# A change to a kernel

A Trainium2 kernel in raw Bass. Each change is traced through the code before it is run; then its result is given, and at the end why.

## The inputs

From the reference program:

~~~python
D_MODEL = 1024
BATCH = 1
SEQ = 256
DEPTH = 1
A_HEADS = 8
A_HEAD_DIM = 64
A_WIDTH = A_HEADS * A_HEAD_DIM
MOBA_BLOCK = 256
MOBA_TOPK = 3
MOBA_QCHUNK = 128
M_HEADS = 4
M_HEAD_DIM = 128
M_WIDTH = M_HEADS * M_HEAD_DIM
M_CONV = 4
M_CHUNK = 64
N_EXPERTS = 32
TOP_K = 4
D_FF = 1024
SWIGLU_LIMIT = 7.0
SWIGLU_ALPHA = 1.702
MOE_BLOCK = 256
ROPE_THETA = 10000.0
EPS = 1e-6
NEG = -1e30
IN_SIZES = (A_WIDTH, A_WIDTH, A_WIDTH, M_WIDTH, M_WIDTH, M_WIDTH, M_WIDTH, M_HEADS, M_HEADS, D_MODEL, D_MODEL)
IN_SPLITS = tuple(sum(IN_SIZES[:i + 1]) for i in range(len(IN_SIZES) - 1))
IN_COLS = sum(IN_SIZES)
kernel_name = 'hybrid_moba_mlstm_moe_block'
_drawn_inputs = setup_inputs
def setup_inputs(seed: int = 0) -> dict:
    key = jax.random.key(seed)
    ks = jax.random.split(key, 18)
    f32 = jnp.float32
    L = DEPTH
    def nrm(k, shape, scale):
        return jax.random.normal(k, shape, f32) * scale
    return {
        'x': nrm(ks[0], (BATCH, SEQ, D_MODEL), 1.0),
        'norm_mix_w': 1.0 + nrm(ks[1], (L, D_MODEL), 0.02),
        'w_in': nrm(ks[2], (L, D_MODEL, IN_COLS), D_MODEL ** -0.5),
        'm_conv_w': nrm(ks[3], (L, M_CONV, 2 * M_WIDTH), M_CONV ** -0.5),
        'm_conv_b': nrm(ks[4], (L, 2 * M_WIDTH), 0.01),
        'm_gate_bias': jnp.concatenate([nrm(ks[5], (L, M_HEADS), 0.1),
                                        3.0 + 3.0 * jax.random.uniform(ks[6], (L, M_HEADS), f32)], axis=-1),
        'm_head_norm_w': 1.0 + nrm(ks[7], (L, M_WIDTH), 0.02),
        'w_branch': nrm(ks[8], (L, A_WIDTH + M_WIDTH, D_MODEL), A_WIDTH ** -0.5),
        'w_out': nrm(ks[9], (L, D_MODEL, D_MODEL), D_MODEL ** -0.5),
        'norm_ffn_w': 1.0 + nrm(ks[10], (L, D_MODEL), 0.02),
        'w_router': nrm(ks[11], (L, D_MODEL, N_EXPERTS), D_MODEL ** -0.5),
        'b_router': nrm(ks[12], (L, N_EXPERTS), 0.01),
        'w_mlp1': nrm(ks[13], (L, N_EXPERTS, D_MODEL, 2 * D_FF), D_MODEL ** -0.5),
        'b_mlp1': nrm(ks[14], (L, N_EXPERTS, 2 * D_FF), 0.01),
        'w_mlp2': nrm(ks[15], (L, N_EXPERTS, D_FF, D_MODEL), D_FF ** -0.5),
        'b_mlp2': nrm(ks[16], (L, N_EXPERTS, D_MODEL), 0.01),
        'norm_final_w': 1.0 + nrm(ks[17], (D_MODEL,), 0.02),
    }
def setup_inputs(seed=0):
    import zlib
    import numpy as np
    out = dict(_drawn_inputs(seed))
    spreads = {}
    factors = {'m_conv_b': 3.531,
     'm_head_norm_w': 2.82,
     'b_mlp1': 8.0,
     'b_mlp2': 8.0,
     'norm_final_w': 2.869}
    for name, (base, spread) in spreads.items():
        noise = np.random.default_rng([zlib.crc32(name.encode()), seed]).standard_normal(out[name].shape)
        drawn = base * np.exp(spread * noise) if base else spread * noise
        out[name] = __import__('jax').numpy.asarray(drawn.astype(out[name].dtype))
    for name, factor in factors.items():
        out[name] = (out[name] * factor).astype(out[name].dtype)
    return out
~~~

## The kernel

This version passes the check below. Parts that the changes do not touch are left out, as marked.

~~~python
from contextlib import ExitStack
import numpy as np
import concourse.bass as bass
from concourse import mybir
F32 = mybir.dt.float32
F32R = mybir.dt.float32r
BF16 = mybir.dt.bfloat16
I32 = mybir.dt.int32
ALU = mybir.AluOpType
ACT = mybir.ActivationFunctionType
AX = mybir.AxisListType.X
P = 128
S = 256
TT = S // P
D = 1024
KB = D // P
AH, ADH = 8, 64
MH, MDH = 4, 128
AW = AH * ADH
MW = MH * MDH
CONV = 4
E = 32
TOPK = 4
FF = 1024
C = 64
NR = S // C
# ... lines 27 to 29 left out
PIECES = 3
EPS = 1e-6
NEG = -1e30
N = 512
# ... lines 34 to 38 left out
SLOT = 2 * FF
RING = 12
HALF = SLOT // N
Q_BRANCH = 2 * len(SLICES)
Q_OUT = Q_BRANCH + 4
Q_MOE = Q_OUT + 4
ITEMS = E + S * TOPK // C
PER_EXPERT = 12
assert RING == PER_EXPERT
MIX_RING = 7
HI_RING = 4
SLOTS = [(q + MIX_RING - 1) % MIX_RING for q in range(Q_MOE - 1)] + [MIX_RING]
SLOTS += list(range(MIX_RING + 1, RING)) + SLOTS[Q_BRANCH:Q_MOE]
assert sorted(SLOTS[Q_MOE:]) == list(range(RING))
PAIRS = [SLOTS[Q_MOE + k] for k in range(0, PER_EXPERT, 2)]
assert all(SLOTS[Q_MOE + 2 * i + 1] == at + 1 for i, at in enumerate(PAIRS))
ROWS = 4
# ... lines 56 to 77 left out
def slot_of(q):
    return SLOTS[q]
def build(nc, x, norm_mix_w, w_in, m_conv_w, m_conv_b, m_gate_bias, m_head_norm_w, w_branch, w_out,
          norm_ffn_w, w_router, b_router, w_mlp1, b_mlp1, w_mlp2, b_mlp2, norm_final_w, table, out):
    with ExitStack() as ctx:
        def sb(name, shape, dt=F32):
            return ctx.enter_context(nc.sbuf_tensor(name, shape, dt))
        def sem(name):
            return ctx.enter_context(nc.semaphore(name))
        base = -(-nc.sbuf_base // 32) * 32
        ring = sb("ring", [P, RING, SLOT])
# ... lines 89 to 101 stand in the diff
        wgate = sb("wgate", [P, KB, 2 * MH])
# ... lines 103 to 120 stand in the diff
        sgm = sb("sgm", [P, TT, D])
        hm_at = -(-nc.sbuf_base // 32) * 32
# ... lines 123 to 132 stand in the diff
        sg = sga[:, :, :].rearrange("p t (a s) -> p (t a) s", s=S)
        dg = smo[:, :, :].rearrange("p t (a s) -> p (t a) s", s=P)
# ... lines 135 to 144 stand in the diff
        ylo = (yalo, ymlo)
        ohi = [nc.alloc_sbuf_tensor_at(f"out_hi{j}", [P, 2, D], F32R, offset=at)
               for j, at in enumerate((gr_at, qk_at, mqk_at, vaug_at))]
        mg = sga
        mhi = [nc.alloc_sbuf_tensor_at(f"merged_hi{t}", [P, KB, P], F32R, offset=at)
               for t, at in enumerate((xhi_at + 4 * 4 * S, pre_at + 4 * 4 * S))]
        mlo = [nc.alloc_sbuf_tensor_at(f"merged_lo{t}", [P, KB, P], F32R, offset=at)
               for t, at in enumerate((xhi_at, pre_at))]
# ... lines 153 to 157 left out
        first_item = sb("first_item", [1, E + 2], I32)
        item_expert = sb("item_expert", [1, ITEMS + 1], I32)
        item_sum = sb("item_sum", [1, ITEMS + 1])
        b1p = sb("b1p", [PIECES * E, 2 * FF], BF16)
        row_of = sb("row_of", [PIECES * E, C], BF16)
        y_at = -(-nc.sbuf_base // 32) * 32
        y_room = sb("y_room", [P, 2, N])
        y_hi = nc.alloc_sbuf_tensor_at("moe_y_hi", [P, N], F32R, offset=y_at)
        y_lo = nc.alloc_sbuf_tensor_at("moe_y_lo", [P, N], F32R, offset=y_at + 4 * N)
# ... lines 167 to 173 stand in the diff
        xg = moe2[:, 3 * N:4 * N]
        lin = moe[:, 2 * N:3 * N]
        actv = moe[:, 3 * N:4 * N]
        sig = moe2[:, 0:N]
        actT = moe2[:, N:2 * N].rearrange("p (j c) -> p j c", j=4)
        oneh = hm[:, :, 0, 0:C]
        gated = hm[:, :, 1, :]
        gatedT = smo[:, 0, 0:S]
        B = [ctx.enter_context(nc.psum_tensor(f"bank{i}", [P, N], F32)) for i in range(8)]
        s_wffn = sem("norm_ffn_w_in")
# ... lines 184 to 189 stand in the diff
        s_gate = sem("w_gate_in")
        mlo_ready = sem("merged_lo")
        yhi_ready = sem("mixer_y_hi_ready")
        xh_even, xh_odd, xlow = sem("x_hi_even"), sem("x_hi_odd"), sem("x_lo")
        sumsq, meansq, root, rstd = sem("sumsq"), sem("meansq"), sem("root"), sem("rstd")
# ... lines 195 to 209 left out
        p_turned, pT_ready, apv, yaT_ready = sem("p_turned"), sem("pT_ready"), sem("a_pv"), sem("yaT_ready")
        ym_turned, ymT_ready = sem("ym_turned"), sem("ymT_ready")
        branched, gated_br, merged = sem("branched"), sem("gated_branch"), sem("merged")
        mg_turned, mgT_ready, mixed, resid = sem("merged_turned"), sem("mergedT_ready"), sem("mixed"), sem("resid")
        logits_done, router = sem("logits_done"), sem("router")
        rexp = sem("router_exp")
        opened, gated_zero, yw_zero, b2_in, lgT_ready = (sem("opened"), sem("gated_zero"), sem("y_zero"), sem("b_mlp2_in"),
# ... lines 217 to 219 left out
        b1_in, b1_step, b1_ready = sem("b1_in"), sem("b1_step"), sem("b1_pieces")
# ... lines 221 to 240 left out
        def loads_before(q):
            return SLOTS[:q].count(SLOTS[q])
        def raw(u):
            return ring[:, slot_of(u), :].rearrange("p (k n) -> p k n", n=N)
        def lo_flat(u):
            return xlo_as_raw[:, :] if slot_of(u) == MIX_RING else rlo[:, slot_of(u), :]
        def hi_flat(u):
            if u >= Q_OUT:
                return ohi[u - Q_OUT][:, :, :].rearrange("p b n -> p (b n)")
            return whi[:, u % HI_RING].rearrange("p k n -> p (k n)")
        def by_k(flat):
            return flat.rearrange("p (k n) -> p k n", n=N)
# ... lines 253 to 257 left out
        def _(sp):
            for t in range(TT):
                sp.dma_start(xs[:, t, :], x[0, t * P:(t + 1) * P, :]).then_inc(s_x, 16)
            sp.dma_start(cst[:, K_ID:K_ID + P], table[:, K_ID:K_ID + P]).then_inc(s_ident, 16)
            for u in range(Q_BRANCH):
                if u == 3:
                    sp.dma_start(cst[:, K_ID + P:K_END], table[:, K_ID + P:K_END]).then_inc(s_cst, 16)
                if u == 5:
                    sp.dma_start(wr[:, :, :], w_router[0].rearrange("(k p) n -> p k n", p=P)).then_inc(s_wr, 16)
                    sp.dma_start(brt[:, :], b_router[0:1, :].broadcast_to([P, E])).then_inc(s_wr, 16)
                if u >= MIX_RING:
                    sp.wait_ge(slots_used, u - MIX_RING + 1)
                c, k0 = COL[SLICES[u // 2]], (u % 2) * HALF * P
                src = w_in2[k0:k0 + HALF * P, c:c + N].rearrange("(k p) n -> p k n", p=P)
                sp.dma_start(raw(u), src).then_inc(landed[slot_of(u)], 16)
            for q0, w in ((Q_BRANCH, w_branch2), (Q_OUT, w_out2)):
                for j in range(4):
                    sp.wait_ge(slots_used, min(q0 + j - MIX_RING + 1, Q_BRANCH))
# ... lines 276 to 298 stand in the diff
            pool.memset(warm[:, 1:2], 1.0).then_inc(pads, 1)
            pool.memset(pre[:, :, 0:3], 0.0).then_inc(pads, 1)
            pool.memset(vaug[:, :, :, MDH:MDH + 1], 1.0).then_inc(pads, 1)
            pool.memset(wgh[:, :, :].bitcast(F32), 0.0).then_inc(gate_pad, 1)
            pool.memset(wgl[:, :, :].bitcast(F32), 0.0).then_inc(gate_pad, 1)
            pool.memset(y_hi[:, :].bitcast(F32), 0.0).then_inc(yw_zero, 1)
            pool.memset(y_lo[:, :].bitcast(F32), 0.0).then_inc(yw_zero, 1)
            pool.memset(b2t[:, :], 0.0).then_inc(yw_zero, 1)
        @block.scalar
        def _(act):
# ... lines 309 to 313 left out
            act.dma_start(wgate[:, :, :], w_in2[:, O_MI:O_MI + 2 * MH].rearrange("(k p) n -> p k n", p=P))\
               .then_inc(s_gate, 16)
            for g in range(2):
                act.dma_start(gbias[:, g:g + 1], m_gate_bias[0, g * MH:(g + 1) * MH].rearrange("(h a) -> h a", a=1))\
# ... lines 318 to 328 stand in the diff
                          .then_inc(sumsq, 1)
                    act.wait_ge(meansq, TT * i + t + 1)
                    nc.scalar.activation(st[:, 4 + t:5 + t], st[:, 2 + t:3 + t], ACT.Sqrt).then_inc(root, 1)
            def take(name, outs, func=ACT.Copy):
                n = SLICES.index(name)
                act.wait_ge(slots_used, 2 * n + 2)
                for j in range(2):
                    src = B[2 * (n % 2) + j][:, :]
                    dst = outs(j)
                    if len(dst.shape) == 3:
                        src = src.rearrange("p (a b) -> p a b", a=dst.shape[1])
                    nc.scalar.activation(dst, src, func).then_inc(taken[name], 1)
            def split(*units):
                for u in units:
                    act.wait_ge(landed[slot_of(u)], 16 * (loads_before(u) + 1))
                    if HI_RING <= u < Q_OUT:
                        act.wait_ge(hi_used, u - HI_RING + 1)
                        act.wait_ge(lo_ready, u - HI_RING + 1)
                    nc.scalar.activation(hi_flat(u), ring[:, slot_of(u), :], ACT.Copy).then_inc(hi_ready, 1)
            act.wait_ge(pads, 3)
            preload(ACT.Sqrt)
            norm_root(0)
            split(0)
            act.wait_ge(cols_ready, 1)
            for k in (2, 3, 6, 7):
                act.wait_ge(xT_turned, k // 2 + 1)
                nc.scalar.activation(xhi[:, k, :], B[4 + k // 2][:, (k % 2) * S:(k % 2 + 1) * S], ACT.Copy,
# ... lines 356 to 359 left out
            nc.scalar.activation(wgh[:, :, 0:2 * 32].rearrange("p k (g m) -> p k g m", g=2)[:, :, :, 0:MH],
                                 wgate[:, :, :].rearrange("p k (g m) -> p k g m", g=2), ACT.Copy).then_inc(gate_hi, 1)
# ... lines 362 to 391 left out
            for h in range(MH):
                off = B[4 + h // 2][:, (h % 2) * S + P:(h % 2) * S + 2 * P]
                for b, (src, s0) in enumerate(((dg[:, 2 * h, :], 0), (off, 0), (dg[:, 2 * h + 1, :], 1))):
                    nc.scalar.activation(wm[:, h, b, :], src, ACT.Exp, bias=gcol[:, 0, s0, h:h + 1]).then_inc(wexp, 1)
# ... lines 396 to 401 left out
            take("mo", lambda j: smo[:, j, :], ACT.Sigmoid)
            for b in range(4):
                act.wait_ge(qkT_turned, b + 1)
                nc.scalar.activation(qkT[:, 2 * b:2 * b + 2, :], B[4 + b][:, :].rearrange("p (a s) -> p a s", a=2), ACT.Copy)\
# ... lines 406 to 416 left out
            def take_pT(h):
                act.wait_ge(p_turned, h + 1)
                if h >= 4:
                    act.wait_ge(apv, 2)
                nc.scalar.activation(pt[:, h % 4, :], B[4 + h % 4][:, 0:3 * P], ACT.Copy).then_inc(pT_ready, 1)
# ... lines 422 to 424 left out
            take("ga0", lambda j: sga[:, j, 0:N], ACT.Sigmoid)
# ... lines 426 to 428 left out
            take("ga1", lambda j: sga[:, j, N:D], ACT.Sigmoid)
# ... lines 430 to 433 left out
            take("gm0", lambda j: sgm[:, j, 0:N], ACT.Sigmoid)
            for h in range(4, AH):
                take_pT(h)
            split(23, 24, 25)
            take("gm1", lambda j: sgm[:, j, N:D], ACT.Sigmoid)
# ... lines 439 to 470 stand in the diff
                                     B[5 + 2 * t][:, :].rearrange("p (k s) -> p k s", k=4), ACT.Copy).then_inc(xT_odd, 1)
            preload(ACT.Exp)
            act.wait_ge(neg_top, 1)
            for t in range(TT):
                nc.scalar.activation(lg[:, t, 2, :], lg[:, t, 0, :], ACT.Exp, bias=mx8[:, t, 8:9]).then_inc(rexp, 1)
            def take_xg(ready):
                act.wait_ge(gath, ready)
                nc.scalar.activation(xg.rearrange("p (s q) -> p s q", s=ROWS),
                                     B[6][:, :].rearrange("p (q s) -> p s q", s=ROWS), ACT.Copy).then_inc(xg_out, 1)
            take_xg(1)
            items = act.value_load(first_item[0:1, E:E + 1], min_val=1, max_val=ITEMS - 1)
            with act.Fori(0, items) as i:
                act.wait_ge(slots_used, i * PER_EXPERT + (Q_MOE + KB))
# ... lines 484 to 486 left out
                nc.scalar.activation(actT[:, 2:4, :], B[4][:, 0:2 * P].rearrange("p (j c) -> p j c", j=2), ACT.Copy)\
                  .then_inc(actT_b, 1)
                act.wait_ge(gate_summed, i + 1)
                act.wait_ge(slots_used, i * PER_EXPERT + (Q_MOE + PER_EXPERT))
                nc.scalar.activation(y_hi[:, :], B[7][:, :], ACT.Copy, scale=slot_gate[:, 0:1]).then_inc(yh_ready, 1)
            preload(ACT.Sqrt)
            norm_root(2)
            for t in range(TT):
                act.wait_ge(normed, t + 1)
                act.dma_start(out[0, t * P:(t + 1) * P, :], xn[:, t, :]).then_inc(out_sem, 16)
        @block.tensor
        def _(pe):
# ... lines 499 to 503 left out
            def turn():
                pe.wait_ge(xn_ready, TT)
                for k in range(KB):
                    for t in range(TT):
                        last = nc.tensor.transpose(B[4 + k // 2][:, (k % 2) * S + t * P:(k % 2) * S + (t + 1) * P],
                                                   xn[:, t, k * P:(k + 1) * P], ident)
                    if k % 2:
                        last.then_inc(xT_turned, 1)
            def turn_tile(t):
                pe.wait_ge(xn_ready, TT + t + 1)
                for k in range(KB):
                    last = nc.tensor.transpose(B[4 + 2 * t + k // 4][:, (k % 4) * P:(k % 4 + 1) * P],
                                               xn[:, t, k * P:(k + 1) * P], ident)
                    if k % 4 == 3:
                        last.then_inc(xT_turned, 1)
            def project(n, between=None):
                if n >= 2:
                    pe.wait_ge(taken[SLICES[n - 2]], 2)
                for u in (2 * n, 2 * n + 1):
                    w_hi, w_lo = by_k(hi_flat(u)), by_k(lo_flat(u))
                    for part, (w, x) in enumerate(((w_hi, xhi), (w_hi, xlo), (w_lo, xhi))):
# ... lines 525 to 534 left out
                        for j in range(2):
                            bank = B[2 * (n % 2) + j]
                            first, end = part == 0 and u % 2 == 0, part == 2 and u % 2 == 1
# ... lines 538 to 551 left out
                    last.then_inc(slots_used, 1)
# ... lines 553 to 595 left out
            for h in range(MH):
# ... lines 597 to 600 left out
                mm(o[:, S:S + MDH + 1], wm[:, h, 2, :], vaug[:, 1, h, :], start=False, stop=True).then_inc(mpv, 1)
# ... lines 602 to 623 left out
            def attend(h):
# ... lines 625 to 631 left out
                if h % 2:
                    last.then_inc(apv, 1)
# ... lines 634 to 668 left out
            def turn_merged(t):
                for k in range(KB):
                    if k % 4 == 0:
                        pe.wait_ge(merged, 2 * t + k // 4 + 1)
# ... lines 673 to 676 left out
            for c in range(2 * TT):
# ... lines 678 to 702 left out
                else:
                    last.then_inc(slots_used, 4)
            for c in range(2 * TT):
# ... lines 706 to 728 left out
                else:
                    last.then_inc(slots_used, 4)
# ... lines 731 to 755 left out
            def gather(ready):
                pe.wait_ge(onehot, ready)
                for t in range(TT):
                    for g in range(2):
                        last = mm(B[6][g * C:(g + 1) * C, :], oneh[:, t, :], xn[:, t, g * N:(g + 1) * N],
                                  start=(t == 0), stop=(t == TT - 1), skip_group_check=True)
                last.then_inc(gath, 1)
            def turn_router_gates(ready):
                pe.wait_ge(gated_ready, ready)
# ... lines 765 to 767 left out
            def turn_gates(ready):
                pe.wait_ge(gated_ready, ready)
# ... lines 770 to 773 left out
            def turn_rows(ready):
                pe.wait_ge(xg_out, ready)
# ... lines 776 to 778 left out
            def scatter_b2():
                for t in range(TT):
                    for g in range(2):
                        for c in range(2):
                            o = c * C
                            mm(B[2 * t + g][o:o + C, :], gatedT[g * C:(g + 1) * C, t * P + o:t * P + o + C],
                               b2t[g * C:(g + 1) * C, :], start=False, stop=False, skip_group_check=True)
            def scatter(done):
                for t in range(TT):
                    for y in (y_hi, y_lo):
                        for g in range(2):
                            last = mm(B[2 * t + g][:, :], ohT[g * C:(g + 1) * C, t, :], y[g * C:(g + 1) * C, :],
# ... lines 791 to 798 left out
            pe.wait_ge(b2_in, 32)
            pe.wait_ge(yw_zero, 3)
            pe.sem_inc(yh_ready, 1)
            pe.sem_inc(yl_ready, 1)
            pe.wait_ge(opened, 2 * TT)
            pe.wait_ge(gT_ready, 1)
            scatter_b2()
# ... lines 806 to 813 stand in the diff
                    for g in range(2):
                        last = mm(B[4 + u][g * C:(g + 1) * C, :], row_of[:, :],
                                  b1p[:, u * FF + g * N:u * FF + (g + 1) * N], start=True, stop=False,
                                  skip_group_check=True)
# ... lines 818 to 833 stand in the diff
                scatter(scat)
                gather(2 * i + 4)
                pe.wait_ge(act_ready, i + 1)
                for j in range(4):
# ... lines 838 to 841 left out
                last.then_inc(turned_b, 1)
                turn_rows(i + 2)
                turn_gates(3 * i + 5)
                pe.wait_ge(actT_a, i + 1)
# ... lines 846 to 858 stand in the diff
            pe.sem_inc(last_rows, 1)
            pe.wait_ge(last_rows, 1)
            scatter(last_scat)
        @block.vector
        def _(dve):
            v = nc.vector
            def norm(i, t):
                n = TT * i + t + 1
                dve.wait_ge(sumsq, n)
                v.tensor_scalar(st[:, 2 + t:3 + t], st[:, t:t + 1], 1.0 / D, EPS, ALU.mult, ALU.add).then_inc(meansq, 1)
# ... lines 869 to 873 left out
            for t in range(TT):
                v.tensor_tensor_reduce(xn[:, t, :], xs[:, t, :], xs[:, t, :], 1.0, 0.0, ALU.mult, ALU.add,
                                       st[:, t:t + 1]).then_inc(sumsq, 1)
            for t in range(TT):
                norm(0, t)
                v.tensor_scalar(xn[:, t, :], xs[:, t, :], st[:, 6 + t:7 + t], None, ALU.mult).then_inc(xn_ready, 1)
# ... lines 880 to 882 left out
            def lows(*units):
                for u in units:
                    dve.wait_ge(hi_ready, u + 1)
                    v.tensor_tensor(lo_flat(u), ring[:, slot_of(u), :], hi_flat(u).bitcast(F32), ALU.subtract)\
                     .then_inc(lo_ready, 1)
            for half in range(2):
                for k in (4 * half, 4 * half + 1):
                    dve.wait_ge(xT_turned, k // 2 + 1)
                    src = B[4 + k // 2][:, (k % 2) * S:(k % 2 + 1) * S]
                    v.tensor_scalar(xhi[:, k, :], src, wcol(NORM_MIX + k), None, ALU.mult).then_inc(xh_even, 1)
                for k in range(4 * half, 4 * half + 4):
                    if k % 2 == 0:
                        if k % 4 == 0:
                            dve.wait_ge(xh_even, 2 * half + 2)
                        else:
                            dve.wait_ge(xh_odd, 2 * half + 2)
                    src = B[4 + k // 2][:, (k % 2) * S:(k % 2 + 1) * S]
                    v.scalar_tensor_tensor(out=xlo[:, k, :], in0=src, scalar=wcol(NORM_MIX + k),
                                           in1=xhi[:, k, :].bitcast(F32), op0=ALU.mult, op1=ALU.subtract).then_inc(xlow, 1)
                lows(half)
# ... lines 903 to 912 left out
            v.tensor_scalar(gr[:, 0, :], B[4][0:MH, 0:S], gbias[:, 0:1], None, ALU.add).then_inc(grow, 1)
            dve.wait_ge(f_moved, 1)
            v.tensor_scalar(gr[:, 1, :], gr[:, 1, :], gbias[:, 1:2], None, ALU.add).then_inc(grow, 1)
# ... lines 916 to 921 left out
            v.tensor_scalar(gr[:, 3, :], gr[:, 3, :], 1.0, None, ALU.add).then_inc(grow, 1)
# ... lines 923 to 926 left out
            v.tensor_tensor_scan(gr[:, 2, :], gr[:, 4, :], gr[:, 4, :], 0.0, ALU.add, ALU.bypass).then_inc(grow, 1)
# ... lines 928 to 935 left out
            def convolve(g):
                dve.wait_ge(tap, MH * (g + 1))
                for j in range(CONV - 2, -1, -1):
                    for b in range(MH * g, MH * (g + 1)):
# ... lines 940 to 942 left out
                        v.scalar_tensor_tensor(out=mqk[:, b, :], in0=pre[:, b, j:j + S], scalar=w,
                                               in1=mqk[:, b, :], op0=ALU.mult, op1=ALU.add).then_inc(conv, 1)
# ... lines 945 to 949 left out
            def rotate(g):
                name = "ak" if g else "aq"
                n = SLICES.index(name)
                dve.wait_ge(slots_used, 2 * n + 2)
                for t in range(TT):
                    src = B[2 * (n % 2) + t][:, :].rearrange("p (h d) -> p h d", h=AH)
# ... lines 956 to 960 left out
                    v.tensor_tensor(a, src, cos, ALU.mult).then_inc(rope_step, 1)
                    v.tensor_tensor(b[:, :, 32:64], src[:, :, 0:32], sin, ALU.mult).then_inc(rope_step, 1)
                    v.tensor_tensor(b[:, :, 0:32], src[:, :, 32:64], sin, ALU.mult).then_inc(taken[name], 1)
# ... lines 964 to 966 left out
                    v.tensor_tensor(o[:, :, 32:64], a[:, :, 32:64], b[:, :, 32:64], ALU.add).then_inc(rope_step, 1)
# ... lines 968 to 978 left out
            v.tensor_copy(gcol[:, 0, :, :], B[6][:, 0:8].rearrange("p (t h) -> p t h", t=TT)).then_inc(gcols, 1)
            dve.wait_ge(gcols, 1)
            maskT = cst[:, K_MASKT:K_MASKT + P]
            for b in range(2):
                dst = dg[:, 4 * b:4 * b + 4, :]
                src = B[4 + b][:, :].rearrange("p (a s) -> p a s", a=4)
# ... lines 985 to 999 left out
            for h in range(MH):
# ... lines 1001 to 1007 left out
                v.tensor_tensor(dn[:, h, 0, :], dn[:, h, 0, :], gcol[:, 1, :, h], ALU.max).then_inc(mden, 1)
# ... lines 1009 to 1020 left out
            v.tensor_reduce(hs[:, 0, :, :].rearrange("p t h -> p (t h)"), hsq.rearrange("p (a d) -> p a d", a=8),
                            AX, ALU.add).then_inc(hnorm, 1)
            dve.wait_ge(hnorm, 2)
            v.tensor_scalar(hs[:, 1, :, :], hs[:, 0, :, :], 1.0 / MDH, EPS, ALU.mult, ALU.add).then_inc(hnorm, 1)
# ... lines 1025 to 1032 left out
            v.tensor_tensor(hall, hall, smo[:, :, :].rearrange("p t n -> p (t n)"), ALU.mult).then_inc(ym, 1)
            lows(15)
            mask = cst[:, K_MASK:K_MASK + P]
            def head_max(h):
                dve.wait_ge(scored, h + 1)
                o = B[4 + h % 4]
                for t in range(TT):
                    d = o[:, 2 * P * t:2 * P * t + P]
                    v.tensor_tensor(d, d, mask, ALU.add).then_inc(masked, 1)
# ... lines 1042 to 1055 left out
            def take_yaT(j):
                dve.wait_ge(apv, j + 1)
                src = B[4 + 2 * (j % 2)][:, 0:S]
                v.tensor_copy(yhi[:, j, :], src).then_inc(yhi_ready, 1)
                dve.wait_ge(yhi_ready, (0, 0, MH, MH)[j] + j + 1)
                v.tensor_tensor(yalo[:, j, :], src, yhi[:, j, :].bitcast(F32), ALU.subtract).then_inc(yaT_ready, 1)
# ... lines 1062 to 1069 left out
            for b in range(MH):
                dve.wait_ge(ym_turned, MH // 2)
                src = B[4 + b // 2 * 2 + 1][:, (b % 2) * S:(b % 2 + 1) * S]
                v.tensor_scalar(yhi[:, MH + b, :], src, wcol(HEAD_W + b), None, ALU.mult).then_inc(yhi_ready, 1)
                dve.wait_ge(yhi_ready, 2 + b + 1)
                v.scalar_tensor_tensor(out=ylo[1][:, b, :], in0=src, scalar=wcol(HEAD_W + b),
# ... lines 1076 to 1093 left out
            for c in range(2 * TT):
# ... lines 1095 to 1097 left out
                else:
                    dve.wait_ge(slots_used, Q_OUT)
                cut = slice(n * N, (n + 1) * N)
                v.tensor_tensor(sga[:, t, cut], B[2 - 2 * (c % 2)][:, :], sga[:, t, cut], ALU.mult).then_inc(gated_br, 1)
                v.tensor_tensor(sgm[:, t, cut], B[2 - 2 * (c % 2) + 1][:, :], sgm[:, t, cut], ALU.mult).then_inc(gated_br, 1)
                dve.wait_ge(gated_br, 2 * c + 2)
# ... lines 1104 to 1109 stand in the diff
            def b1_rest(part):
# ... lines 1111 to 1131 stand in the diff
                v.scalar_tensor_tensor(out=xn[:, t, :], in0=xs[:, t, :], scalar=st[:, 6 + t:7 + t], in1=wffn,
                                       op0=ALU.mult, op1=ALU.mult).then_inc(xn_ready, 1)
                dve.wait_ge(xT_turned, 4 + 2 * t + 1)
                v.tensor_copy(xnT[:, 0:4, t * P:(t + 1) * P], B[4 + 2 * t][:, :].rearrange("p (k s) -> p k s", k=4))\
                 .then_inc(xT_even, 1)
# ... lines 1137 to 1143 left out
            v.tensor_copy(lgT, B[4][:, 0:S]).then_inc(lgT_ready, 1)
            dve.wait_ge(logits_done, 2)
            v.tensor_reduce(lg[:, :, 5, :], B[5][:, 0:TT * P].rearrange("p (t j e) -> p t e j", t=TT, j=4), AX, ALU.add)\
             .then_inc(logit_sum, 1)
            dve.wait_ge(logit_sum, 1)
            v.tensor_tensor(lg[:, :, 0, :], lg[:, :, 5, :], brt[:, :].unsqueeze(1).broadcast_to([P, TT, E]), ALU.add)\
# ... lines 1150 to 1163 left out
            v.tensor_scalar(cnt[:, 0, :], B[4][0:1, 0:E], C + 0.5, 1.0, ALU.is_gt, ALU.add).then_inc(count_step, 1)
            v.tensor_scalar(cnt[:, 1, :], B[4][0:1, 0:E], 2 * C + 0.5, None, ALU.is_gt).then_inc(count_step, 1)
            v.tensor_scalar(cnt[:, 2, :], B[4][0:1, 0:E], 3 * C + 0.5, None, ALU.is_gt).then_inc(count_step, 1)
            dve.wait_ge(count_step, 3)
            v.tensor_tensor(cnt[:, 0, :], cnt[:, 0, :], cnt[:, 1, :], ALU.add).then_inc(count_step, 1)
            dve.wait_ge(count_step, 4)
            v.tensor_tensor(cnt[:, 0, :], cnt[:, 0, :], cnt[:, 2, :], ALU.add).then_inc(count_step, 1)
            dve.wait_ge(count_step, 5)
            v.tensor_tensor_scan(cnt[:, 3, :], cnt[:, 0, :], cnt[:, 0, :], 0.0, ALU.add, ALU.bypass).then_inc(count_step, 1)
            v.memset(first_item[:, 0:1], 0).then_inc(count_step, 1)
            dve.wait_ge(count_step, 7)
            v.tensor_copy(first_item[:, 1:E + 1], cnt[:, 3, :]).then_inc(firsts, 1)
            v.tensor_scalar(first_item[:, E + 1:E + 2], cnt[:, 3, E - 1:E], 1.0, None, ALU.add).then_inc(firsts, 1)
            dve.wait_ge(ranked, 1)
            for t in range(TT):
                v.scalar_tensor_tensor(out=pos[:, t, 0:E], in0=B[6][:, t * E:(t + 1) * E], scalar=1.0,
                                       in1=lg[:, t, 1, :], op0=ALU.add, op1=ALU.mult).then_inc(pos_step, 1)
            dve.wait_ge(pos_step, 2)
            v.tensor_scalar(pos[:, :, 0:E], pos[:, :, 0:E], -1.0, None, ALU.add).then_inc(pos_ready, 1)
            v.memset(pos[:, :, E:E + 1], -1.0).then_inc(pos_ready, 1)
            v.memset(gate[:, :, E:E + 1], 0.0).then_inc(pos_ready, 1)
            def place(e, i):
                after = dve.value_load(first_item[0:1, bass.ds(e + 1, 1)], min_val=1, max_val=ITEMS)
                r = nc.s_assert_within(after - 1 - i, 0, NR - 1, skip_runtime_bounds_check_because=
                                       "an expert has 1 to NR tiles, by the sum that made the table")
                return cst[:, bass.ds(r * C + K_IOTA, C)], [pos[:, t, bass.ds(e, 1)] for t in range(TT)]
            def one_hots(e, i):
                places, at = place(e, i)
                for t in range(TT):
                    v.tensor_scalar(oneh[:, t, :], places, at[t], None, ALU.is_equal).then_inc(onehot, 1)
            def take_xgT(ready):
                dve.wait_ge(xg_turned, ready)
# ... lines 1196 to 1203 left out
            v.tensor_reduce(mx8[:, :, 9:10].rearrange("p t a -> p (t a)"), lg[:, :, 4, :], AX, ALU.add).then_inc(router, 1)
# ... lines 1205 to 1207 left out
            v.tensor_tensor(gate[:, :, 0:E], lg[:, :, 4, :], mx8[:, :, 10:11].broadcast_to([P, TT, E]), ALU.mult)\
             .then_inc(gates_ready, 1)
            dve.wait_ge(gates_ready, 1)
            dve.wait_ge(gated_zero, 2)
            for g in range(2):
                v.tensor_copy(gated[:, :, g * C:g * C + E], gate[:, :, 0:E]).then_inc(gated_ready, 1)
            def bias_row(e):
# ... lines 1215 to 1221 stand in the diff
             .then_inc(count_step, 1)
            dve.wait_ge(count_step, 8)
            v.tensor_reduce(item_sum[:, 0:ITEMS], spread, AX, ALU.add).then_inc(count_step, 1)
            dve.wait_ge(count_step, 9)
            v.tensor_copy(item_expert[:, 0:ITEMS], item_sum[:, 0:ITEMS]).then_inc(tabled, 1)
# ... lines 1227 to 1230 left out
            items = dve.value_load(first_item[0:1, E:E + 1], min_val=1, max_val=ITEMS - 1)
            with dve.Fori(0, items) as i:
                e = dve.value_load(item_expert[0:1, bass.ds(i, 1)], min_val=0, max_val=E)
                places, at = place(e, i)
                dve.wait_ge(gt_turned, i + 1)
                for t in range(TT):
                    v.tensor_scalar(gated[:, t, :].rearrange("p (g s) -> p g s", g=2),
                                    places.unsqueeze(1).broadcast_to([P, 2, C]), at[t], None, ALU.is_equal)\
                     .then_inc(gated_ready, 1)
                v.tensor_copy(cst[:, K_GATE:K_GATE + TT], gate[:, :, bass.ds(e, 1)].rearrange("p t a -> p (t a)"))\
                 .then_inc(gated_ready, 1)
                dve.wait_ge(gath, i + 1)
                after_this = dve.value_load(item_expert[0:1, bass.ds(i + 1, 1)], min_val=0, max_val=E)
# ... lines 1244 to 1246 left out
                dve.wait_ge(slots_used, i * PER_EXPERT + (Q_MOE + KB))
# ... lines 1248 to 1253 left out
                v.scalar_tensor_tensor(out=actv.rearrange("p (s q) -> p q s", s=ROWS),
                                       in0=B[4][:, :].rearrange("p (q s) -> p q s", s=ROWS), scalar=LIMIT,
                                       in1=lin.rearrange("p (q s) -> p q s", s=ROWS), op0=ALU.min, op1=ALU.mult)\
# ... lines 1257 to 1261 left out
                v.tensor_reduce(slot_gate[:, :], B[5][:, P:P + TT * (P + TT + 1)].rearrange("p (t s) -> p t s", t=TT)[:, :, 0],
                                AX, ALU.add).then_inc(gate_summed, 1)
# ... lines 1264 to 1269 left out
            for t in range(TT):
                dve.wait_ge(last_scat, t + 1)
                for n in range(2):
                    cut = slice(n * N, (n + 1) * N)
                    v.tensor_tensor(xs[:, t, cut], B[2 * t + n][:, :], xs[:, t, cut], ALU.add).then_inc(resid, 1)
            dve.wait_ge(s_small2, 16)
# ... lines 1276 to 1297 left out
~~~

## The check

Each version is built for the chip and then run in the instruction-level simulator with its race detector on. The run must end, and the outputs must be finite and agree with the reference within bounds. A version can fail by a data race, a semaphore race, a deadlock, NaN or inf, wrong values, a read of memory that it has not written, or a refusal by the build. The simulator fills memory that was never written with NaN and refuses most reads of bytes that still belong to an earlier tile.

## Change 1, to the kernel above

~~~diff
--- before.py
+++ after.py
@@ -89,13 +89,6 @@
         cst = sb("cst", [P, K_END])
         xs = sb("xs", [P, TT, D])
         xn = sb("xn", [P, TT, D])
-        xhi_at = -(-nc.sbuf_base // 32) * 32
-        xhi_room = sb("xhi_room", [P, KB, S])
-        xhi = nc.alloc_sbuf_tensor_at("xhi", [P, KB, S], F32R, offset=xhi_at)
-        xlo = nc.alloc_sbuf_tensor_at("xlo", [P, KB, S], F32R, offset=base + 4 * SLOT * MIX_RING)
-        whi = nc.alloc_sbuf_tensor_at("whi", [P, HI_RING, HALF, N], F32R, offset=base + 4 * SLOT * (MIX_RING + 1))
-        rlo = nc.alloc_sbuf_tensor_at("rlo", [P, MIX_RING, SLOT], F32R, offset=base)
-        xlo_as_raw = nc.alloc_sbuf_tensor_at("out3_lo", [P, SLOT], F32R, offset=base + 4 * SLOT * MIX_RING)
         rows = sb("rows", [60, P])
         cols = sb("cols", [P, 60])
         gbias = sb("gbias", [MH, 2])
@@ -103,18 +96,31 @@
         wr = sb("wr", [P, KB, E])
         brt = sb("brt", [P, E])
         st = sb("st", [P, 16])
+        warm = sb("warm", [1, 2])
+        gcol = sb("gcol", [P, 2, TT, MH])
+        late_at = xhi_at = -(-nc.sbuf_base // 32) * 32
+        late = nc.alloc_sbuf_tensor_at("late_slots", [P, 2 * HALF, SLOT], F32, offset=late_at)
+        xhi_room = sb("xhi_room", [P, KB, S])
+        xhi = nc.alloc_sbuf_tensor_at("xhi", [P, KB, S], F32R, offset=xhi_at)
+        xlo = nc.alloc_sbuf_tensor_at("xlo", [P, KB, S], F32R, offset=base + 4 * SLOT * MIX_RING)
+        whi = nc.alloc_sbuf_tensor_at("whi", [P, HI_RING, HALF, N], F32R, offset=base + 4 * SLOT * (MIX_RING + 1))
+        rlo = nc.alloc_sbuf_tensor_at("rlo", [P, MIX_RING, SLOT], F32R, offset=base)
+        xlo_as_raw = nc.alloc_sbuf_tensor_at("out3_lo", [P, SLOT], F32R, offset=base + 4 * SLOT * MIX_RING)
         pre_at = -(-nc.sbuf_base // 32) * 32
         pre = sb("pre", [P, 2 * MH, S + 3])
         mqk_at = -(-nc.sbuf_base // 32) * 32
         mqk = sb("mqk", [P, 2 * MH, S])
-        warm = sb("warm", [1, 2])
         gr_at = -(-nc.sbuf_base // 32) * 32
         gr = sb("gr", [MH, 8, S])
-        gcol = sb("gcol", [P, 2, TT, MH])
         wm = sb("wm", [P, MH, 3, P])
         vaug_at = -(-nc.sbuf_base // 32) * 32
         vaug = sb("vaug", [P, TT, MH, MDH + 1])
         av = sb("av", [P, TT, AW])
+        qk_at = -(-nc.sbuf_base // 32) * 32
+        qk = sb("qk", [P, 2, TT, AW])
+        rt_at = -(-nc.sbuf_base // 32) * 32
+        rt = sb("rt", [P, 2, AW])
+        late_rest = sb("late_rest", [P, (late_at + 4 * 2 * HALF * SLOT - nc.sbuf_base) // 4])
         smo = sb("smo", [P, TT, MW])
         sga = sb("sga", [P, TT, D])
         sgm_at = -(-nc.sbuf_base // 32) * 32
@@ -123,10 +129,6 @@
         hm = sb("hm", [P, TT, MH, MDH])
         dn = sb("dn", [P, MH, 3, TT])
         hs = sb("hs", [P, 4, TT, MH])
-        qk_at = -(-nc.sbuf_base // 32) * 32
-        qk = sb("qk", [P, 2, TT, AW])
-        rt_at = -(-nc.sbuf_base // 32) * 32
-        rt = sb("rt", [P, 2, AW])
         am = sb("am", [P, AH, 4, TT])
         xnT = sga[:, :, :].rearrange("p t (a s) -> p (t a) s", s=S)
         qkT = xn[:, :, :].rearrange("p a (b s) -> p (a b) s", s=S)
@@ -135,10 +137,10 @@
         ps = wm[:, :, :, :].rearrange("p h b s -> p h (b s)")
         pt = mqk[:, :, :].rearrange("p a s -> p (a s)")[:, 0:4 * 3 * P].rearrange("p (a s) -> p a s", a=4)
         wffn = smo[:, :, :].rearrange("p t n -> p (t n)")
-        wfin = wm[:, :, :, :].rearrange("p h b s -> p (h b s)")[:, 0:D]
+        wfin = ring[:, PAIRS[0], 0:D]
         wgh = nc.alloc_sbuf_tensor_at("w_gate_hi", [P, KB, P], F32R, offset=sgm_at)
         wgl = nc.alloc_sbuf_tensor_at("w_gate_lo", [P, KB, P], F32R, offset=sgm_at + 4 * KB * P)
-        lgT = rt[:, 0, 0:S]
+        lgT = smo[:, 1, 0:S]
         yhi = nc.alloc_sbuf_tensor_at("yhi", [P, 2 * MH, S], F32R, offset=pre_at)
         yalo = nc.alloc_sbuf_tensor_at("yalo", [P, 4, S], F32R, offset=rt_at)
         ymlo = nc.alloc_sbuf_tensor_at("ymlo", [P, MH, S], F32R, offset=hm_at)
@@ -167,7 +169,7 @@
         ohT = nc.alloc_sbuf_tensor_at("one_hot_T", [P, TT, P], F32R, offset=hm_at + 4 * S)
         b2t = sb("b2t", [P, N])
         slot_gate = sb("slot_gate", [P, 1])
-        b1raw = sgm[0:PIECES * E, :, :].rearrange("p t n -> p (t n)")
+        b1raw = xn[0:PIECES * E, :, :].rearrange("p t n -> p (t n)")
         moe = sga[:, :, :].rearrange("p t n -> p (t n)")
         moe2 = sgm[:, :, :].rearrange("p t n -> p (t n)")
         xgT = moe[:, 0:N].rearrange("p (j g s) -> p j g s", j=4, g=2)
@@ -184,6 +186,7 @@
         s_x, s_cst, s_rows = sem("x_in"), sem("constants_in"), sem("rows_in")
         s_small, s_small2, s_wr = sem("small_in"), sem("late_small_in"), sem("router_in")
         landed = [sem(f"slot{i}_landed") for i in range(RING)]
+        late_landed = [sem(f"late_pair{i}_landed") for i in range(4)]
         slots_used = sem("slots_used")
         hi_ready, hi_used, lo_ready = sem("w_hi_ready"), sem("w_hi_used"), sem("w_lo_ready")
         s_ident, gate_pad, gate_hi, gate_lo = sem("ident_in"), sem("w_gate_padded"), sem("w_gate_hi"), sem("w_gate_lo")
@@ -276,23 +279,37 @@
                     dst = ring[:, slot_of(q0 + j), :].rearrange("p (b n) -> p b n", b=2)
                     src = w[2 * P * j:2 * P * (j + 1), :].rearrange("(b p) n -> p b n", p=P)
                     sp.dma_start(dst, src).then_inc(landed[slot_of(q0 + j)], 16)
-            def expert(e, freed):
-                for i, at in enumerate(PAIRS):
-                    sp.wait_ge(slots_used, freed(2 * i + 1))
-                    dst = ring[:, at:at + 2, :].rearrange("p a n -> p (a n)")
-                    if i < 4:
-                        g, half = i // 2, i % 2
-                        src = w_mlp1[0, e, g * N:(g + 1) * N, :].rearrange("(p s) n -> p (s n)", s=ROWS)
-                        src = src[:, half * 2 * SLOT:(half + 1) * 2 * SLOT]
-                    else:
-                        g = i - 4
-                        src = w_mlp2[0, e, g * N:(g + 1) * N, :].rearrange("(p s) n -> p (s n)", s=ROWS)
-                    sp.dma_start(dst, src).then_inc(landed[at], 16)
-            expert(0, lambda k: (Q_OUT, Q_OUT, Q_MOE)[k // 4])
+            def first_matrix(e, i, dst, signal):
+                g, half = i // 2, i % 2
+                src = w_mlp1[0, e, g * N:(g + 1) * N, :].rearrange("(p s) n -> p (s n)", s=ROWS)
+                sp.dma_start(dst.rearrange("p a n -> p (a n)"), src[:, half * 2 * SLOT:(half + 1) * 2 * SLOT])\
+                  .then_inc(signal, 16)
+            def second_matrix(e, g):
+                at = PAIRS[4 + g]
+                src = w_mlp2[0, e, g * N:(g + 1) * N, :].rearrange("(p s) n -> p (s n)", s=ROWS)
+                sp.dma_start(ring[:, at:at + 2, :].rearrange("p a n -> p (a n)"), src).then_inc(landed[at], 16)
+            sp.wait_ge(slots_used, Q_OUT)
+            for i in range(4):
+                first_matrix(0, i, ring[:, PAIRS[i]:PAIRS[i] + 2, :], landed[PAIRS[i]])
+            sp.wait_ge(slots_used, Q_MOE)
+            for g in range(2):
+                second_matrix(0, g)
+            for i in range(4):
+                first_matrix(1, i, late[:, 2 * i:2 * i + 2, :], late_landed[i])
             sp.wait_ge(tabled, 1)
-            with sp.Fori(1, E) as e:
+            tiles = sp.value_load(first_item[0:1, 1:2], min_val=1, max_val=NR)
+            for g in range(2):
+                sp.wait_ge(slots_used, tiles * PER_EXPERT + (Q_MOE - PER_EXPERT + KB + 2 * g + 2))
+                second_matrix(1, g)
+            with sp.Fori(2, E) as e:
                 before = sp.value_load(first_item[0:1, bass.ds(e, 1)], min_val=1, max_val=ITEMS - 1)
-                expert(e, lambda k: before * PER_EXPERT + (Q_MOE - PER_EXPERT + k + 1))
+                for i in range(4):
+                    sp.wait_ge(slots_used, before * PER_EXPERT + (Q_MOE - PER_EXPERT + 2 * i + 2))
+                    first_matrix(e, i, late[:, 2 * i:2 * i + 2, :], late_landed[i])
+                for g in range(2):
+                    sp.wait_ge(slots_used, before * PER_EXPERT + (Q_MOE - PER_EXPERT + KB + 2 * g + 2))
+                    second_matrix(e, g)
+            sp.dma_start(wfin, norm_final_w.rearrange("(a d) -> a d", a=1).broadcast_to([P, D])).then_inc(s_small2, 16)
             sp.wait_ge(out_sem, 16 * TT)
         @block.gpsimd
         def _(pool):
@@ -318,11 +335,8 @@
                    .then_inc(s_small, 16)
             def preload(func):
                 nc.scalar.activation(warm[:, 0:1], warm[:, 1:2], func).then_inc(warmed, 1)
-            def norm_root(i, between=(None, None)):
-                for t in range(TT):
-                    if t and between[0]:
-                        between[0]()
-                        between[1]()
+            def norm_root(i):
+                for t in range(TT):
                     if i:
                         act.wait_ge(resid, 2 * TT * (i - 1) + 2 * (t + 1))
                         nc.scalar.activation(xn[:, t, :], xs[:, t, :], ACT.Square, accum_out=st[:, t:t + 1])\
@@ -439,32 +453,31 @@
             act.wait_ge(mbc, MH + 1)
             split(26)
             act.wait_ge(scored, AH)
+            for part in range(PIECES):
+                act.dma_start(b1raw[part * E:(part + 1) * E, :], b_mlp1[0]).then_inc(b1_in, 16)
+            act.wait_ge(yw_zero, 3)
+            for g in range(2):
+                act.dma_start(b2t[g * C:g * C + E, :], b_mlp2[0, :, g * N:(g + 1) * N]).then_inc(b2_in, 16)
             split(27)
             act.wait_ge(apv, 4)
             split(28, 29)
             act.wait_ge(ym, 3)
             act.dma_start(wffn, norm_ffn_w[0:1, :].broadcast_to([P, D])).then_inc(s_wffn, 16)
-            act.wait_ge(apv, 4)
-            act.dma_start(wfin, norm_final_w.rearrange("(a d) -> a d", a=1).broadcast_to([P, D]))\
-               .then_inc(s_small2, 16)
+            def b1_piece(part, ready):
+                act.wait_ge(b1_step, ready)
+                rows_of = slice(0, (PIECES, 2, 1)[part] * E)
+                nc.scalar.activation(b1p[rows_of, :], b1raw[rows_of, :], ACT.Copy).then_inc(b1_ready, 1)
+            b1_piece(0, 1)
             for t in range(TT):
                 for b in range(2):
                     act.wait_ge(mg_turned, 2 * t + b + 1)
                     src = B[4 + 2 * t + b][:, :].rearrange("p (k s) -> p k s", k=4)
                     nc.scalar.activation(mhi[t][:, 4 * b:4 * b + 4, :], src, ACT.Copy).then_inc(mgT_ready, 1)
-            act.wait_ge(merged, 2 * TT)
-            for part in range(PIECES):
-                act.dma_start(b1raw[part * E:(part + 1) * E, :], b_mlp1[0]).then_inc(b1_in, 16)
-            act.wait_ge(yw_zero, 3)
-            for g in range(2):
-                act.dma_start(b2t[g * C:g * C + E, :], b_mlp2[0, :, g * N:(g + 1) * N]).then_inc(b2_in, 16)
-            def b1_piece(part, ready):
-                act.wait_ge(b1_step, ready)
-                rows_of = slice(0, (PIECES, 2, 1)[part] * E)
-                nc.scalar.activation(b1p[rows_of, :], b1raw[rows_of, :], ACT.Copy).then_inc(b1_ready, 1)
+            b1_piece(1, 2)
             preload(ACT.Sqrt)
-            b1_piece(0, 1)
-            norm_root(1, (lambda: b1_piece(1, 2), lambda: b1_piece(2, 3)))
+            b1_piece(2, 3)
+            act.wait_ge(b1_ready, PIECES)
+            norm_root(1)
             for t in range(TT):
                 act.wait_ge(xT_turned, 4 + 2 * t + 2)
                 nc.scalar.activation(xnT[:, 4:8, t * P:(t + 1) * P],
@@ -806,8 +819,7 @@
             pe.wait_ge(b1_ready, PIECES)
             pe.wait_ge(tabled, 1)
             items = pe.value_load(first_item[0:1, E:E + 1], min_val=1, max_val=ITEMS - 1)
-            with pe.Fori(0, items) as i:
-                e = pe.value_load(item_expert[0:1, bass.ds(i, 1)], min_val=0, max_val=E - 1)
+            def item(i, second_landed, first_landed, first):
                 pe.wait_ge(gT_ready, i + 1)
                 pe.wait_ge(row_ready, i + 1)
                 for u in range(2):
@@ -818,16 +830,15 @@
                 last.then_inc(biased, 1)
                 pe.wait_ge(xg_ready, i + 1)
                 for k in range(KB):
-                    q = slot_of(Q_MOE + k)
                     if k == 1:
                         pe.wait_ge(yh_ready, i + 1)
                         pe.wait_ge(yl_ready, i + 1)
                     if k % 2 == 0:
-                        pe.wait_ge(landed[q], e * 16 + 16 * (loads_before(Q_MOE + k) + 1))
+                        first_landed(k // 2)
                     for u in range(2):
                         for g in range(2):
                             last = mm(B[4 + u][g * C:(g + 1) * C, :], xgT[:, k % 4, k // 4, :],
-                                      ring[:, q, u * FF + g * N:u * FF + (g + 1) * N],
+                                      first[k][:, u * FF + g * N:u * FF + (g + 1) * N],
                                       start=False, stop=(k == KB - 1), skip_group_check=True)
                     if k % 2:
                         last.then_inc(slots_used, 2)
@@ -846,13 +857,25 @@
                 pe.wait_ge(actT_b, i + 1)
                 for h in range(2):
                     q = PAIRS[4 + h]
-                    pe.wait_ge(landed[q], e * 16 + 16 * (loads_before(Q_MOE + KB + 2 * h) + 1))
+                    second_landed(h)
                     for j in range(4):
                         for g in range(2):
                             last = mm(B[7][g * C:(g + 1) * C, :], actT[:, j, h * C:(h + 1) * C],
                                       ring[:, q + j // 2, (j % 2) * D + g * N:(j % 2) * D + (g + 1) * N],
                                       start=(j == 0 and h == 0), stop=(j == 3 and h == 1), skip_group_check=True)
                     last.then_inc(slots_used, 2)
+            def landings(k):
+                return 16 * (loads_before(Q_MOE + k) + 1)
+            tiles = pe.value_load(first_item[0:1, 1:2], min_val=1, max_val=NR)
+            with pe.Fori(0, tiles) as i:
+                item(i, lambda h: pe.wait_ge(landed[PAIRS[4 + h]], landings(KB + 2 * h)),
+                     lambda p: pe.wait_ge(landed[PAIRS[p]], landings(2 * p)),
+                     [ring[:, slot_of(Q_MOE + k), :] for k in range(KB)])
+            with pe.Fori(tiles, items) as i:
+                e = pe.value_load(item_expert[0:1, bass.ds(i, 1)], min_val=1, max_val=E - 1)
+                item(i, lambda h: pe.wait_ge(landed[PAIRS[4 + h]], e * 16 + landings(KB + 2 * h)),
+                     lambda p: pe.wait_ge(late_landed[p], e * 16),
+                     [late[:, k, :] for k in range(KB)])
             pe.wait_ge(gT_ready, items + 1)
             pe.wait_ge(yh_ready, items + 1)
             pe.wait_ge(yl_ready, items + 1)
@@ -1104,6 +1127,9 @@
                 v.tensor_tensor(mg[:, t, cut], sga[:, t, cut], sgm[:, t, cut], ALU.add).then_inc(merged, 1)
                 if c < 2:
                     lows(26 + 2 * c, 27 + 2 * c)
+                if c == 1:
+                    dve.wait_ge(b1_in, 16 * PIECES)
+                    v.tensor_scalar(b1raw[:, FF:2 * FF], b1raw[:, FF:2 * FF], 1.0, None, ALU.add).then_inc(b1_step, 1)
                 if c == 2:
                     take_merged_lo(0)
             take_merged_lo(1)
@@ -1111,21 +1137,17 @@
                 dve.wait_ge(b1_ready, part + 1)
                 rows_of = slice(0, (2 - part) * E)
                 v.tensor_tensor(b1raw[rows_of, :], b1raw[rows_of, :], b1p[rows_of, :], ALU.subtract).then_inc(b1_step, 1)
+            b1_rest(0)
             for t in range(TT):
                 for n in range(2):
                     c = 2 * t + n
                     cut = slice(n * N, (n + 1) * N)
-                    if c == 2:
-                        b1_rest(0)
                     if c < 2 * TT - 1:
                         dve.wait_ge(mixed, c + 1)
                     else:
                         dve.wait_ge(slots_used, Q_MOE)
                     v.tensor_tensor(xs[:, t, cut], B[(c + 2) % 4][:, :], xs[:, t, cut], ALU.add).then_inc(resid, 1)
                     if c == 0:
-                        dve.wait_ge(b1_in, 16 * PIECES)
-                        v.tensor_scalar(b1raw[:, FF:2 * FF], b1raw[:, FF:2 * FF], 1.0, None, ALU.add).then_inc(b1_step, 1)
-                    if c == 2:
                         b1_rest(1)
                 norm(1, t)
                 dve.wait_ge(s_wffn, 16)
@@ -1215,7 +1237,7 @@
                 v.tensor_copy(row_of[:, :], cst[0:PIECES * E, bass.ds(e + K_ROW, 1)].broadcast_to([PIECES * E, C]))\
                  .then_inc(row_ready, 1)
             v.tensor_copy(row_of[:, :], cst[0:PIECES * E, K_ROW:K_ROW + 1].broadcast_to([PIECES * E, C])).then_inc(row_ready, 1)
-            spread = qk[0:1, :, :, :].rearrange("p a t n -> p (a t n)")[:, 0:ITEMS * E].rearrange("p (i e) -> p i e", e=E)
+            spread = moe[0:1, N:N + ITEMS * E].rearrange("p (i e) -> p i e", e=E)
             dve.wait_ge(mg_turned, 2 * TT)
             v.tensor_tensor(spread, cnt[:, 3, :].unsqueeze(1).broadcast_to([1, ITEMS, E]),
                             cst[0:1, K_IOTA:K_IOTA + ITEMS].unsqueeze(2).broadcast_to([1, ITEMS, E]), ALU.is_le)\
~~~

### Trace

1. Hunks in order.
 - Allocation: `warm`, `gcol` move up. `late` is [P, 8, 2048] F32 at `late_at = xhi_at`, laid over xhi_room, pre, mqk, gr, wm, vaug, av, qk, rt and a new `late_rest`.
 - Aliases: `wfin` goes to ring slot `PAIRS[0]`, `lgT` to `smo[:, 1, 0:S]`, `b1raw` from sgm to xn, `spread` from qk to `moe[0:1, N:...]`.
 - Semaphores: four `late_landed`.
 - SP: expert 0 uses the ring, later first matrices use `late`, second matrices stay in `PAIRS[4:6]`; the `wfin` DMA comes last.
 - ACT: `norm_root` loses its interleave; b1/b2 DMAs and `b1_piece` move earlier.
 - PE: the item body becomes `item`, run by two loops.
 - DVE: b1 steps move.

2. Sizes. From xhi_at: 8192 + 8288 + 8192 + 8192 + 6144 + 4128 + 4096 + 8192 + 4096 = 59520 bytes. `late` needs 4*8*2048 = 65536, so `late_rest` is 6016 bytes (1504 words) and smo starts past the end of late. Every listed size is a multiple of 32, so alignment leaves no gap.

3. Does 6016 more fit? Printed tensors now sum to: ring 98304, xs and xn 16384, the small ones before late 2304, late 65536, smo/sga/sgm 20480, hm 4096, dn/hs/am 480, item tables 528, b1p 4096, row_of 128, y_room 4096, b2t 2048, slot_gate 4: 218484. The old version was 212468 before cst and the router tables, so it already passes 208 KiB (212992) with them, and the effective limit is higher. Against the active 224 KiB (229376), at most 10892 bytes remain for cst, lg, pos, gate, cnt and mx8. K_END is not printed, so the total cannot be completed; lg is about 1.5 KB and a table near 1000 columns 4 KB. Nothing printed shows an overflow.

4. Slots. SLICES has 11 entries (7168/1024 worth of 512-wide pieces), so Q_BRANCH = 22, Q_OUT = 26, Q_MOE = 30. SLOTS[22..29] = 0,1,2,3,4,5,6,7. PAIRS = 8,10,0,2,4,6. The old thresholds for k = 1,3,5,7 were Q_OUT and for 9,11 Q_MOE; the new code waits Q_OUT for four pairs and Q_MOE for two. Identical.

5. Is `late` free at slots_used 30? Its tenants near the end are mlo/mhi[0] in xhi, yhi and then mlo/mhi[1] in pre, ohi in gr, qk, mqk and vaug+av, and yalo in rt. All are matmul operands of the branch or out projection. PE's increments are attached to matmuls, and the Trainium skill's TensorE page states that matmuls complete in program order; DVE's own last residual chunk uses `wait_ge(slots_used, Q_MOE)`. Earlier users (rope in rt, exps in wm, pt in mqk) feed PE before that. ACT writes ohi, DVE reads it in `lows`, and PE needs those low parts. Ordered.

6. Who still names those bytes after 30? The old `wfin` (wm), `lgT` (rt) and `spread` (qk) did; all three moved. The printed item-loop aliases sit in sga, sgm, hm, smo. Lines 153 to 157 are left out.

7. SP arithmetic. One item adds 2 four times, then 2 twice: 12. Expert 1's second matrix g waits 30+12(tiles-1)+8+2g+2. For tiles = 1: 40 and 42, the values after h = 0 and h = 1 of item 0. For tiles = 4: 76 and 78, item 3. For e = 2 with before = 2: 30+12+2i+2 = 44, 46, 48, 50, item 1's pairs, the last tile of expert 1. For e = 31 the same form holds. Each expert has at least one tile since cnt starts from `+ 1.0`.

8. PE waits. Expert 0: `landings(0)` = 16 (slot 8 unused by earlier loads), `landings(4)` for slot 0 = 16*(4+1) = 80 (u = 1,8,15,22), `landings(10)` for slot 6 = 96 (u = 0,7,14,21,28). The `late` waits are e*16: 16 for e = 1, 32 for e = 2, 496 for e = 31, and each DMA adds 16. Could a later load fill an earlier wait? The next load on a pair is issued only after PE's slots_used for the last tile, which follows its wait. Second matrices: e*16 + 80 or 96, correct at e = 1 with one extra load.

9. Is there a hang between SP and PE? Expert 1's first matrices need only 30; its second ones need expert 0 finished. For e ≥ 2 each load needs only expert e-1's last tile, whose operands were requested earlier. No cycle. The second loop runs from `tiles` (1 to 4) to `items` (at least 32), so i continues and the `i + 1` counts match the single ACT and DVE loops. The new first_item reads follow `tabled`, like the existing loads on SP and PE.

10. `wfin`. In the item loops slot 8 is read only by expert 0's items. The DMA is issued after the e = 31 waits, far past expert 0. ring[8] is 2048 wide and D is 1024. DVE waits `s_small2` 16, still one DMA. SP's wait on out_sem comes after it. Closed.

11. `b1raw` in xn: 96 partitions of 2048 floats. Previous content is qkT; ACT waits `scored, AH`, so PE's score reads are over. Could hsq be in xn? Its lines are left out. Next tenant: ACT's Square in `norm_root(1)`, after b1_step 3 and `wait_ge(b1_ready, PIECES)`, covering DVE's subtractions and ACT's copies.

12. b1 handshake and deadlock.
 - DVE at c = 1 waits b1_in 48, gives step 1; ACT issued those DMAs and split(28, 29) before blocking in b1_piece(0, 1). DVE's `lows(28,29)` therefore proceeds.
 - ACT then copies merged tiles; DVE's `take_merged_lo(0)` at c = 2 comes after step 1, so ACT is free to serve it.
 - DVE `b1_rest(0)` needs ready 1 and gives step 2; ACT b1_piece(1, 2) gives ready 2; DVE's c = 0 of the out loop waits mixed 1, then gives step 3; ACT piece 2 follows, then resid.
 - Rows are 96, 64, 32 on both sides. No cycle.
 - The b2t DMA waits `yw_zero, 3`, from memsets with no printed dependency on late work.

13. `lgT` in smo[:, 1, 0:S] overlaps wffn columns 512 to 767. The last wffn read makes xn[:, 1], which PE transposes before the logits DVE copies, so it is complete. gatedT is smo[:, 0, 0:S], disjoint.

14. `spread`: 48*32 = 1536, columns 512 to 2047, exactly the end of sga. It replaces xnT bytes; DVE has waited logits_done 2, which rests on all xnT matmuls. mg's reads are covered by the kept mg_turned wait. xgT occupies 0 to 511; lin and actv are written in the loop, after `count_step 9` closes the reduce.

15. Operand legality: `late` is F32 like ring, with the same 1024-column halves u, and each matmul writes 512 columns. DMA destinations keep partitions in dim 0.

16. Weighing. The riskiest new access is the DMA of expert 1 into `late` before the router finishes; `sp.wait_ge(slots_used, Q_MOE)` closes it for every printed tenant, and the moves of lgT, spread and wfin remove the later ones. What remains are unseen aliases, the space total, and the register-started `Fori`. No printed fault was found; the forecast is that the version should pass.

Verdict before the run: it passes the check (chance of passing: 84 in 100).

### Result

The version passed the check. It also gave the right result on a Trainium2 chip.

## Why change 1 passed

A near version failed with a data race:

~~~text
RaceCondition: Single-core race (core 0)
WRITE(xn) without proper synchronization with prior op READ(xn) which is Activation instruction #132, but this WRITE is only synchronized with Activation instructions through #130.
Prior Instruction I-524 : ACT Activation wait:S[b1_step]>=3 out=[dt.bfloat16@b1p_set:[[2048, 32], [1, 2048]]] in=[dt.float32@xn_set:[[2048, 32], [1, 2048]], 0, 1, 0] func=ActivationFunctionType.Copy  update:S[b1_pieces]++1
[cut]
~~~

From that version to this one:

~~~diff
--- before.py
+++ after.py
@@ -477,4 +477,5 @@
             preload(ACT.Sqrt)
             b1_piece(2, 3)
+            act.wait_ge(b1_ready, PIECES)
             norm_root(1)
             for t in range(TT):
~~~

The most fragile move puts `b1raw` in `xn`. `b1_piece(2, 3)` makes ACT read `xn` on 32 partitions, and `norm_root(1)` then makes ACT write `xn` with Square. Before the first Square stands a wait on `resid`, which DVE raises, and it says nothing about that last copy. The line that keeps it right is `act.wait_ge(b1_ready, PIECES)`: its third increment comes from the copy itself.

The near version lacks only that line. Its message names the prior read, I-524, a Copy from `xn` that waits on `b1_step` at 3 and increments `b1_pieces`: this is `b1_piece(2, 3)`. The later write is likely the first Square of `norm_root(1)`, as the message cuts it off.

"Only through #130" fits the code. `b1_step` reaches 3 after DVE saw `b1_ready` at 2, so it vouches for `b1_piece(1, 2)`; the preload and the last copy follow. The message supplies the rule: ACT's program order alone does not order this pair. In the kernel before the change, `b1raw` lay in `sgm`, so its copies read no byte of `xn`.

The trace in hindsight. The forecast was right. Step 11 decided it: it named Square as the next tenant of `xn` and cited both `b1_step` 3 and `wait_ge(b1_ready, PIECES)`. Step 16 ranked the load into `late` as riskier, but the near run broke at step 11's place.

Step 4 is false in "7168/1024 worth of 512-wide pieces": that quotient is 7. The 11 slices cover 5632 columns, 5632/512 = 11, so its Q_BRANCH = 22 stands.

Left-out lines or guesses carried part of step 3 (sizes of the router tables and `cst`), step 5 (earlier readers), step 6 (aliases), step 11 (`hsq`) and step 14 (what `logits_done` covers). The pass settles the space total, the unseen aliases and the `Fori` that starts from a register, for this input.

To carry over. When a buffer moves onto bytes that the same engine soon overwrites, check for a wait or an explicit drain that covers the last reader, such as a wait on its own increment. A count raised by another engine may vouch only for an earlier read.
